# A change to a kernel

A Trainium2 kernel in raw Bass. Each change is traced through the code before it is run; then its result is given, and at the end why.

## The inputs

From the reference program:

~~~python
D_MODEL = 2048
BATCH = 1
SEQ = 1024
DEPTH = 1
CHUNK = 64
Q_BLOCK = 128
N_MIXERS = 4
BRANCH = D_MODEL
EPS = 1e-6
NEG_INF = -1e30
DIFF_V_DIM = 256
DIFF_HEADS = BRANCH // DIFF_V_DIM
DIFF_QK_DIM = DIFF_V_DIM // 2
BAND_HEAD_DIM = 64
BAND_HEADS = BRANCH // BAND_HEAD_DIM
BAND_PAST_CHUNKS = 8
BAND_PAST = BAND_PAST_CHUNKS * CHUNK
BAND_LEN = BAND_PAST + CHUNK
REL_CLIP = 256
FOX_HEAD_DIM = 128
FOX_HEADS = BRANCH // FOX_HEAD_DIM
POOL_WINDOWS = (2, 4, 8, 16)
POOL_GROUP = BRANCH // len(POOL_WINDOWS)
kernel_name = "hybrid_interleaved_streaming_encoder"
_drawn_inputs = setup_inputs
def setup_inputs(seed: int = 0) -> dict:
    key = jax.random.key(seed)
    ks = jax.random.split(key, 24)
    f32 = jnp.float32
    def nrm(k, shape, scale):
        return jax.random.normal(k, shape, f32) * scale
    D, W = D_MODEL, BRANCH
    return {
        "x": nrm(ks[0], (BATCH, SEQ, D), 1.0),
        "c": nrm(ks[1], (BATCH, D), 1.0),
        "ada_w": nrm(ks[2], (DEPTH, D, 3 * D), 0.5 * D ** -0.5),
        "ada_b": nrm(ks[3], (DEPTH, 3 * D), 0.02),
        "norm_pre": 1.0 + nrm(ks[4], (DEPTH, D), 0.05),
        "norm_post": 1.0 + nrm(ks[5], (DEPTH, D), 0.05),
        "diff_w_in": nrm(ks[6], (D, 4 * W), D ** -0.5),
        "diff_w_out": nrm(ks[7], (W, D), W ** -0.5),
        "diff_lambda_q1": nrm(ks[8], (DIFF_QK_DIM,), 0.1),
        "diff_lambda_k1": nrm(ks[9], (DIFF_QK_DIM,), 0.1),
        "diff_lambda_q2": nrm(ks[10], (DIFF_QK_DIM,), 0.1),
        "diff_lambda_k2": nrm(ks[11], (DIFF_QK_DIM,), 0.1),
        "diff_subln": 1.0 + nrm(ks[12], (DIFF_V_DIM,), 0.05),
        "band_w_in": nrm(ks[13], (D, 4 * W), D ** -0.5),
        "band_w_out": nrm(ks[14], (W, D), W ** -0.5),
        "band_rel_bias": nrm(ks[15], (BAND_HEADS, 2 * REL_CLIP + 1), 0.5),
        "fox_w_in": nrm(ks[16], (D, 4 * W + FOX_HEADS), D ** -0.5),
        "fox_w_out": nrm(ks[17], (W, D), W ** -0.5),
        "fox_forget_bias": 2.0 + nrm(ks[18], (FOX_HEADS,), 0.5),
        "pool_w_in": nrm(ks[19], (D, 2 * W), D ** -0.5),
        "pool_w_out": nrm(ks[20], (W, D), W ** -0.5),
        "pool_group_w": nrm(ks[21], (len(POOL_WINDOWS), POOL_GROUP, POOL_GROUP), POOL_GROUP ** -0.5),
        "pool_scale": 1.0 + nrm(ks[22], (W,), 0.1),
    }
def setup_inputs(seed=0):
    import zlib
    import numpy as np
    out = dict(_drawn_inputs(seed))
    spreads = {}
    factors = {'norm_pre': 3.249,
     'norm_post': 3.669,
     'diff_lambda_q1': 6.293,
     'diff_lambda_k1': 8.0,
     'diff_lambda_q2': 6.444,
     'diff_lambda_k2': 5.28,
     'diff_subln': 4.149}
    for name, (base, spread) in spreads.items():
        noise = np.random.default_rng([zlib.crc32(name.encode()), seed]).standard_normal(out[name].shape)
        drawn = base * np.exp(spread * noise) if base else spread * noise
        out[name] = __import__('jax').numpy.asarray(drawn.astype(out[name].dtype))
    for name, factor in factors.items():
        out[name] = (out[name] * factor).astype(out[name].dtype)
    return out
~~~

## The kernel

This version passes the check below. Parts that the changes do not touch are left out, as marked.

~~~python
from contextlib import ExitStack
import concourse.bass as bass
from concourse import mybir
F32 = mybir.dt.float32
F32R = mybir.dt.float32r
ALU = mybir.AluOpType
ACT = mybir.ActivationFunctionType
AX = mybir.AxisListType
P = 128
EPS = 1e-6
LAMBDA_INIT = 0.8 - 0.6
MASKED = -1e30
CHUNK = 64
def build(nc, x, c, ada_w, ada_b, norm_pre, norm_post, w_in, w_out, lq1, lk1, lq2, lk2, subln, out):
    _, SEQ, D = x.shape
    VD = subln.shape[0]
    HEADS = D // VD
    KT = D // P
    TT = SEQ // P
    HALF = SEQ // 2
    HT = HALF // P
# ... lines 22 to 25 left out
    LH = HEADS - 1
    UK = 4
    UNITS = KT // UK
    KP = KT // 2
    KB = KP // 2
    PARTS_IN = 4
    GP = PARTS_IN * HEADS
    NP = 7
    NA = GP * NP
    NALL = 2 * NA
# ... lines 36 to 38 left out
    P1, P2, P6, P5, P7, P3, P4 = range(NP)
    C11, C12, C22, C21 = range(4)
    BLOCK = {P2: C11, P7: C22, P3: C12, P4: C21}
    ORDER = (C11, C22, C12, C21)
    AT = {P2: 0, P7: 1, P3: 2, P4: 3}
    PART = (2, 0, 1, 3)
    SPREAD = [(2, 1)] * 4 + [(3, 1)] * 4
    assert sum(map(sum, SPREAD)) == PARTS_IN * NP and len(SPREAD) == NB
# ... lines 47 to 52 left out
    assert PREP0 + 4 * PREP < NA - 14
    GC = HALF
    GROUPS = D // GC
    OUTS = 2 * GROUPS * KT
    REG = OUTS - KT
    END = [(G + 1) * KT - 1 for G in range(2 * GROUPS)]
    STREAM = list(range(REG - KT)) + [u for k in range(KT) for u in (REG - KT + k, REG + k)]
# ... lines 60 to 71 stand in the diff
        def sem(name):
            return ctx.enter_context(nc.semaphore(name))
        base = [nc.sbuf_base]
        def at(name, shape, dt, where=None):
            size = 4
            for n in shape[1:]:
                size *= n
            off = base[0] if where is None else where[0]
            off = (off + 31) // 32 * 32
            t = nc.alloc_sbuf_tensor_at(name, shape, dt, offset=off)
            (base if where is None else where)[0] = off + size
            return t
# ... lines 84 to 99 left out
        rsx = at("rsx", [P, TT], F32)
        yss = at("yss", [P, HT, GROUPS], F32)
# ... lines 102 to 109 stand in the diff
        e1 = at("e1", [P, 2, KB, HALF], F32R)
        x1 = at("x1", [P, KP, TT, P], F32, [x1_at[0]])
        x2 = at("x2", [P, KP, TT, P], F32, [x1_at[0]])
        junk_at = [base[0]]
        blk.append(at("blk4", [P, 2, KB, HALF], F32R))
# ... lines 115 to 117 left out
        assert base[0] == hT_at[0] + 2 * KT * SEQ * 4
        ring_at = [base[0]]
        ring = at("ring", [P, RING, 2, KB, P], F32R)
        s_at = [base[0]]
        sums = at("sums", [P, 4, KB, P], F32)
        cc_at = [base[0]]
        cc = at("cc", [P, CCR, HALF], F32)
        cc_low = at("cc_low", [P, CCR, HALF], F32R, [cc_at[0]])
        mod_row = at("mod_row", [P, AC], F32, [cc_at[0]])
        tA = at("tA", [P, 4, HALF], F32, [cc_at[0] + HALF * 4])
        z5_at = [base[0]]
        x2s = at("x2s", [P, TT, D // 2], F32, [base[0]])
        blk.append(at("blk5", [P, 2, KB, HALF], F32R))
        blk.append(at("blk6", [P, 2, KB, HALF], F32R))
        k_sb = at("k_sb", [P, 4, SEQ], F32R, z5_at)
        v_sb = at("v_sb", [P, TT, 2, VD], F32R, z5_at)
        assert z5_at[0] == base[0]
        slotA = blk
        slotB = [e0, e1] + blk[:5]
        z6 = base[0]
        a_at = [z6]
        ada = at("ada", [P, 4, 2, AC], F32, a_at)
        h32_at = [a_at[0]]
        acc = at("acc", [P, 2, 2, AC], F32, a_at)
        h32 = at("h32", [P, 2, SEQ], F32, h32_at)
# ... lines 143 to 162 stand in the diff
        coef = at("coef", [P, 1], F32, z_at)
        oss = at("oss", [P, 1], F32, z_at)
# ... lines 165 to 175 stand in the diff
        w_raw = at("w_raw", [P, 4, UK, P], F32, s_at)
        ysq = at("ysq", [P, GC], F32, cc_at)
        wl_at = [cc_at[0]]
        y_sb = at("y_sb", [P, HT, D], F32, cc_at)
        x_sb = at("x_sb", [P, HT, D], F32, cc_at)
        wl_hi = at("wl_hi", [P, KT, GC], F32R, wl_at)
        wl_lo = at("wl_lo", [P, KT, GC], F32R, wl_at)
        for used in (base, a_at, b_at, z_at, cc_at, wl_at):
            assert used[0] <= nc.sbuf_usable_end, (used[0], nc.sbuf_usable_end)
        ps = ctx.enter_context(nc.psum_tensor("ps", [P, 8, HALF], F32))
        Y, OB, SC, VX = 2, 3, 4, 7
        def dram(name, shape):
            return nc.dram_tensor(name, shape, F32, kind="Internal").ap()
        d_dr = dram("d_dr", [GP, 4, P, HALF])
        h_dr = dram("h_dr", [NP, P, 2, KB, HALF])
        q_dr = dram("q_dr", [HEADS * 4, P, SEQ])
        k_dr = dram("k_dr", [HEADS * 4, P, SEQ])
        v_dr = dram("v_dr", [HEADS * SEQ, 2, VD])
        z_dr = dram("z_dr", [HEADS * 2, P, SEQ])
        oz_dr = dram("oz_dr", [2, KT, P, SEQ])
# ... lines 196 to 209 left out
        mod_sum_ok = sem("mod_sum_ok")
        xT_mm, h_ev, h_sum, h_hi = sem("xT_mm"), sem("h_ev"), sem("h_sum"), sem("h_hi")
# ... lines 212 to 217 stand in the diff
        prod, ev_a, ev_d = sem("prod"), sem("ev_a"), sem("ev_d")
        d_st = [sem(f"d_st{i}") for i in range(CCR)]
# ... lines 220 to 231 left out
        oz7_ok, y_moved = sem("oz7_ok"), sem("y_moved")
        oz_ld = [sem(f"oz_ld{i}") for i in range(2 * UNITS)]
        wo_in = [sem(f"wo_in{i}") for i in range(4)]
        wo_hi_ok, wo_split, wo_used = sem("wo_hi_ok"), sem("wo_split"), sem("wo_used")
        gpb_in, xh_in = sem("gpb_in"), sem("xh_in")
        last_done = sem("last_done")
        out_done, y_ok, yss_ok = sem("out_done"), sem("y_ok"), sem("yss_ok")
        yms_ok, yr1, yrs_ok, fin, out_st = sem("yms_ok"), sem("yr1"), sem("yrs_ok"), sem("fin"), sem("out_st")
# ... lines 240 to 243 left out
        def group_of(i):
            if i < GP:
                return i
            return PART[(i - GP) % PARTS_IN] * HEADS + (i - GP) // PARTS_IN
        def head_part(i):
            return (i - GP) // PARTS_IN, PART[(i - GP) % PARTS_IN]
# ... lines 250 to 298 left out
        def _(sp):
# ... lines 300 to 321 left out
            def load_raw(i):
                if i >= 2:
                    sp.wait_ge(w_ok, NP * (i - 2) + P4 + 1)
# ... lines 325 to 331 left out
            def load_partial(i, b):
                buf, old = buffer_of(i, b), before_in[i, b]
                if old[0] < GP:
# ... lines 335 to 340 left out
            def store(i, pi):
                h, part = head_part(i)
                b, o = BLOCK[pi], AT[pi]
                m, half = (0, 0, 1, 1)[b], (0, 1, 1, 0)[b]
                buf = buffer_of(i, b)
                tok = slice(half * HALF, (half + 1) * HALF)
                sp.wait_ge(*split_done(i, o))
                if part == 3:
                    sp.dma_start(z_dr[h * 2 + m, :, tok], cc[:, buf]).then_inc(stored[o], 32)
                    return
                for s, src in enumerate((ev[:, o], cc_low[:, buf])):
                    if part == 2:
                        dst = v_dr[h * SEQ + half * HALF:h * SEQ + (half + 1) * HALF].rearrange("(t p) s d -> p t s d", p=P)
                        sp.dma_start(dst[:, :, s, m * P:(m + 1) * P],
                                     src.rearrange("p (t d) -> p t d", t=HT).bitcast(F32)).then_inc(stored[o], 16)
                    else:
                        sp.dma_start((q_dr, k_dr)[part][h * 4 + m * 2 + s, :, tok], src.bitcast(F32)).then_inc(stored[o], 16)
            def load_qk(h, qb):
                a = h * NB + qb
                if qb == 0:
                    for e in range(4):
                        sp.wait_ge(stored[e], (h * 4 + 3) * 32)
# ... lines 363 to 369 stand in the diff
                sp.dma_start(k_sb[:, :, tok].bitcast(F32), k_dr[hd, :, tok].rearrange("s p n -> p s n")).then_inc(k_ld, 16)
            def load_v(h, qb):
# ... lines 372 to 377 left out
                sp.dma_start(v_sb[:, qb].bitcast(F32),
                             v_dr[h * SEQ + qb * P:h * SEQ + (qb + 1) * P]).then_inc(v_ld[qb % 2], 16)
# ... lines 380 to 410 left out
            def store_blk(z):
                j, y = divmod(z, NP)
                sp.wait_ge(h_lo_p, z + 1)
# ... lines 414 to 426 stand in the diff
                    load_raw(i + 2)
                if n >= 2 and (n - 2) % NP in BLOCK:
# ... lines 429 to 434 left out
                    sp.wait_ge(gp_cp, 1)
                    sp.dma_start(gp_dr[:, :], gpT[0:KT, :]).then_inc(gp_st, 16)
# ... lines 437 to 445 stand in the diff
            def slot(n):
                i, pi = divmod(n, NP)
                if n < NA + 2:
                    store_partial((n - 2) // NP, (n - 2) % NP)
                if n == NA + 1:
                    load_partial(GP, C22)
                if n == NA + 2:
# ... lines 453 to 458 stand in the diff
                    if w >= NA and w % NP in BLOCK and w == n - 1 - lag(w):
                        store(*divmod(w, NP))
                for w in (n - 5, n - 4):
                    if w >= NA and w % NP in BLOCK and w == n - 3 - lag(w):
                        f, b = w // NP, BLOCK[w % NP]
                        nxt = {C11: (f + 1, C12), C12: (f + 1, C21), C22: (f + 1, C22), C21: (f + 2, C11)}[b]
                        assert before_in[nxt] == (f, b) if nxt[0] < 2 * GP else True
                        if nxt[0] < 2 * GP:
                            load_partial(*nxt)
            def load_wo(n):
                if n < OUTS:
# ... lines 470 to 474 left out
                    sp.dma_start(w_raw[:, n % 4],
                                 w_out[k * P:(k + 1) * P, g * GC:(g + 1) * GC].rearrange("p (a c) -> p a c", c=P),
                                 ).then_inc(wo_in[n % 4], 16)
# ... lines 478 to 492 stand in the diff
                if n == NA + 26:
                    load_qk(0, 0)
                slot(n)
            n = NA + PARTS_IN * NP
            for h in range(1, HEADS):
                for qb in range(NB):
                    a = (h - 1) * NB + qb
# ... lines 500 to 508 stand in the diff
                        if n == NALL - 3:
                            for j in range(4):
# ... lines 511 to 516 stand in the diff
            OZ_AT = {(0, 1): (2, 0), (0, 2): (2, 1), (1, 1): (3, 0), (1, 2): (3, 1)}
            u = 4
            for qb in range(NB):
                load_v(LH, qb)
                for i in range(3):
# ... lines 522 to 524 left out
                    if (qb, i) in OZ_AT:
                        load_oz_first(*OZ_AT[qb, i])
                    if i == 0:
                        if qb + 1 < NB:
                            load_qk(LH, qb + 1)
                        if qb == 0:
                            for pi in (P3, P4):
                                store(2 * GP - 1, pi)
                        if qb >= NB - UNITS:
                            sp.wait_ge(oz_st, LH * NB * 32)
                            load_oz(1, 0, qb - NB + UNITS)
                        if qb == 3:
                            sp.wait_ge(prod, NALL)
# ... lines 538 to 540 left out
                        if qb == 0:
                            store_oz(LH - 1, NB - 1)
                        load_z(LH, qb)
# ... lines 544 to 551 stand in the diff
                r = (half * HT + t) * P
                if half:
                    for e in range(PARTS):
# ... lines 555 to 561 stand in the diff
            moved = u - 4
            last0 = END[GROUPS - 1]
            n = u
            for u in range(moved, REG):
                for _ in range(2 if u + 4 >= REG - KT else 1):
                    load_wo(n)
                    n += 1
# ... lines 569 to 575 stand in the diff
                    else:
                        load_x(0, e - UNITS)
# ... lines 578 to 587 left out
            sp.wait_ge(out_st, (HT + HT * PARTS) * 16)
        @block.gpsimd
        def _(pool):
# ... lines 591 to 600 left out
            for t in range(TT):
                col = slice(t, t + 1)
# ... lines 603 to 608 left out
            def add_w(i, which):
# ... lines 610 to 617 left out
                one, two = ((a21, a22), (sums[:, 0], a11), (a11, a21), (sums[:, 1], a12))[which]
                TTP(sums[:, which], one, two, ALU.add).then_inc(s_ok, 1)
# ... lines 620 to 638 left out
            def slot(n):
                i, pi = divmod(n, NP)
                if n - 1 >= NA and (n - 1) % NP in BLOCK:
                    f, fp = divmod(n - 1, NP)
                    h, part = head_part(f)
                    if part == 1:
# ... lines 645 to 647 left out
                        TTP(cc_low[:, buf], cc[:, buf], ev[:, o].bitcast(F32), ALU.subtract).then_inc(post_p, 1)
# ... lines 649 to 679 left out
        def _(act):
# ... lines 681 to 686 left out
            def high_w(m):
# ... lines 688 to 695 left out
                if m >= RING:
                    act.wait_ge(prod, m - RING + 1)
# ... lines 698 to 712 left out
            def modulate(y):
                js, q = divmod(y, 4)
                k, half = 2 * js + q // 2, q % 2
# ... lines 716 to 727 left out
            for j in range(4):
# ... lines 729 to 733 left out
                def high_h(y):
# ... lines 735 to 740 left out
                    A(slotA[(P1, P2, P3, P5, P7, P6, P4)[y]][:, 0, j], src, ACT.Copy).then_inc(h_hi, 1)
# ... lines 742 to 749 left out
            def first_out(n):
# ... lines 751 to 753 left out
                act.wait_ge(prod, n + 1)
                if uses[i, b] > 1:
                    act.wait_ge(d_st[buf], 16 * (uses[i, b] - 1))
                A(cc[:, buf], ps[:, bank_of(i, pi)], ACT.Copy, scale=-1.0 if pi == P4 else 1.0).then_inc(ev_a, 1)
# ... lines 758 to 778 left out
            def post_high(n):
# ... lines 780 to 782 left out
                if i > GP:
                    act.wait_ge(stored[o], 32 * (i - GP))
                src = cc[:, buffer_of(i, b)]
                if part == 2:
                    act.wait_ge(vt_mm, 4 * h + o + 1)
                    A(ev[:, o], ps[:, VX], ACT.Copy).then_inc(post_hi, 1)
                else:
                    act.wait_ge(*read_out(i, pi))
                    if part == 3:
                        A(evf[:, o], src, ACT.Tanh, scale=0.5).then_inc(post_hi, 1)
                    else:
                        A(ev[:, o], src, ACT.Copy, scale=QKSCALE if part == 0 else 1.0).then_inc(post_hi, 1)
            def slot_w(n):
                if n == NA:
                    first_out(NA - 1)
                if n + LOOK < NALL:
                    high_w(n + LOOK)
            def posts(n):
                for w in (n - 2, n - 1):
                    if w >= NA and w % NP in BLOCK and w == n - lag(w):
# ... lines 803 to 809 left out
                  bias=nmax[:, m:m + 1], accum_out=lsum[:, m:m + 1]).then_inc(exp_done, 1)
            def oz_high(h, qb):
# ... lines 812 to 818 stand in the diff
                        act.wait_ge(oz_st, a * 32)
                A(dst, ozf[:, :, :], ACT.Copy).then_inc(oz_hi_ok, 1)
            def aT_high(h, qb):
                for half, (b, e) in enumerate(halves(qb)):
                    act.wait_ge(t_done, turned(h * NB + qb, half))
                    A(aT_hi[:, b:e], ps[:, SC + half].rearrange("p (n c) -> p n c", c=P)[:, 0:e - b],
# ... lines 825 to 834 left out
            def split_next(u):
                n = u + 1
                if n < REG:
                    act.wait_ge(wo_in[POS[n] % 4], (POS[n] // 4 + 1) * 16)
                    if n < 2:
                        act.wait_ge(prod, NALL - 1)
# ... lines 841 to 843 left out
                if REG - KT <= n < REG:
# ... lines 845 to 848 left out
                    A(wl_hi[:, m - REG].rearrange("p (a c) -> p a c", c=P), w_raw[:, POS[m] % 4],
                      ACT.Copy).then_inc(wo_hi_ok, 1)
            for n in range(NA, NA + PARTS_IN * NP):
# ... lines 852 to 875 left out
            def y_square(G, t):
# ... lines 877 to 881 left out
                A(ysq[:, :], ps[:, OUT_BANK[t]], ACT.Square, accum_out=yss[:, t, G % GROUPS:G % GROUPS + 1]).then_inc(yss_ok, 1)
# ... lines 883 to 922 left out
        def _(dve):
            V = nc.vector
            TTV, STT = V.tensor_tensor, V.scalar_tensor_tensor
            dve.wait_ge(c_e, 1)
            V.tensor_scalar(cexp[:, :], cexp[:, :], 1.0, None, ALU.add).then_inc(c_ok, 1)
            dve.wait_ge(c_ok, 1)
            V.reciprocal(cexp[:, :], cexp[:, :]).then_inc(c_ok, 1)
            dve.wait_ge(c_ok, 2)
            TTV(cact[:, :], craw[:, :], cexp[:, :], ALU.mult).then_inc(c_ok, 1)
            dve.wait_ge(cols_t, 1)
            V.tensor_copy(cols[:, 0:R_LAM + 4], ps[:, OB, 0:R_LAM + 4]).then_inc(cols_ok, 1)
            dve.wait_ge(cols_ok, 1)
            TTV(lamp[:, 0:1], cols[:, R_LAM:R_LAM + 1], cols[:, R_LAM + 1:R_LAM + 2], ALU.mult).then_inc(lam_p, 1)
            TTV(lamp[:, 1:2], cols[:, R_LAM + 2:R_LAM + 3], cols[:, R_LAM + 3:R_LAM + 4], ALU.mult).then_inc(lam_p, 1)
            V.tensor_scalar(sub8[:, :], cols[:, R_SUB:R_SUB + 2], (1.0 - LAMBDA_INIT) / 2, None, ALU.mult).then_inc(cols_ok, 1)
            dve.wait_ge(lam_e, 1)
            TTV(lam[:, 2:3], lam[:, 1:2], lam[:, 0:1], ALU.subtract).then_inc(lam_ok, 1)
            dve.wait_ge(lam_ok, 1)
            V.tensor_scalar(lam[:, 3:4], lam[:, 2:3], -LAMBDA_INIT, None, ALU.add).then_inc(lam_ok, 1)
            def low_w(m):
# ... lines 943 to 947 left out
                TTV(ring[:, slot_, 1], src, ring[:, slot_, 0].bitcast(F32), ALU.subtract).then_inc(w_ok, 1)
# ... lines 949 to 964 left out
            for t in range(TT):
                dve.wait_ge(x_rs, t + 1)
                V.tensor_scalar(x1[:, :, t, :], x1[:, :, t, :], rsx[:, t:t + 1], None, ALU.mult).then_inc(x_sc, 1)
            for ch in range(4):
# ... lines 969 to 973 left out
                TTV(mod[:, k:k + 2], ps[:, SC, 0:2], cols[:, R_B + k:R_B + k + 2], ALU.add).then_inc(mod_sum_ok, 1)
# ... lines 975 to 979 left out
                def low_h(y):
# ... lines 981 to 983 left out
                    dst = slotA[(P1, P2, P3, P5, P7, P6, P4)[y]]
                    TTV(dst[:, 1, ch], src, dst[:, 0, ch].bitcast(F32), ALU.subtract).then_inc(h_lo_d, 1)
# ... lines 986 to 996 left out
            def first_out(n):
# ... lines 998 to 1000 left out
                dve.wait_ge(prod, n + 1)
                dve.wait_ge(ev_a, 4 * i + {P2: 1, P3: 2, P7: 3}[pi])
                if pi == P7:
                    STT(buf, bank, -1.0, buf, ALU.mult, ALU.subtract).then_inc(ev_d, 1)
                else:
                    TTV(buf, bank, buf, ALU.add).then_inc(ev_d, 1)
            def ada_row(w):
# ... lines 1008 to 1015 left out
                dst, src = acc[:, ch % 2, g % 2], ada[:, s % 4, w % 2]
# ... lines 1017 to 1022 left out
            def mod_cols(w):
                dve.wait_ge(mod_mm, w + 1)
                if w < 4:
                    k = 2 * (4 + w)
                    TTV(mod[:, k:k + 2], ps[:, OB, 0:2], cols[:, R_B + k:R_B + k + 2], ALU.add).then_inc(mod_sum_ok, 1)
# ... lines 1028 to 1032 left out
                else:
                    k = 2 * KT + 4 * (w - 4)
                    TTV(mod[:, k:k + 4], ps[:, OB, 0:4], cols[:, R_B + k:R_B + k + 4], ALU.add).then_inc(mod_ok, 1)
# ... lines 1036 to 1039 left out
            for n in range(NA):
# ... lines 1041 to 1049 left out
                if n == ADA0 + 16 * MODS + 6:
                    dve.wait_ge(gp_mm, 1)
                    V.tensor_copy(gpT[0:KT, :], ps[0:KT, OB, 0:P]).then_inc(gp_cp, 1)
                if 0 <= n - SCALE0 < TT:
# ... lines 1054 to 1056 left out
                    V.tensor_scalar(x2[:, :, t, :], x2[:, :, t, :], rsx[:, t:t + 1], None, ALU.mult).then_inc(x_sc, 1)
# ... lines 1058 to 1060 left out
            def take(n):
# ... lines 1062 to 1064 left out
                dve.wait_ge(prod, n + 1)
                if pi in (P1, P6, P5, P4):
                    dve.wait_ge(d_ld[buffer_of(i, b)], 16 * loads[i, b])
                else:
                    dve.wait_ge(ev_d, 3 * GP + NP * (i - GP) + {P2: P1, P7: P5, P3: P6}[pi] + 1)
# ... lines 1070 to 1096 left out
            def posts(n):
                for w in (n - 2, n - 1):
                    if w >= NA and w % NP in BLOCK and w == n - lag(w):
                        post_low(w)
            def maxes(h, qb, m):
# ... lines 1102 to 1105 left out
                V.memset(ps[0:CHUNK, bank + qb // HT, qb % HT * P + CHUNK:(qb % HT + 1) * P], MASKED).then_inc(masked, 1)
                dve.wait_ge(masked, a * 2 + m + 1)
                V.tensor_reduce(out=nmax[:, m:m + 1], in_=ps[:, bank:bank + 2].rearrange("p b n -> p (b n)")[:, 0:n],
                                axis=AX.X, op=ALU.max, negate=True).then_inc(max_done, 1)
            def out_scale(h, qb):
# ... lines 1111 to 1114 left out
                V.tensor_scalar(o_sb[:, :], ps[:, OB, 0:VD], ofac[:, 0:1], None, ALU.mult).then_inc(o_ok, 1)
            def gate(h, qb):
# ... lines 1117 to 1121 left out
                for m in range(2):
                    i = STT(ozf[:, m], ps[:, OB, VD + m * P:VD + (m + 1) * P], sub8[:, m:m + 1],
                            z_sb[:, m], ALU.mult, ALU.mult)
                i.then_inc(ozf_ok, 1)
            def oz_low(h, qb):
# ... lines 1127 to 1134 stand in the diff
            def combine(h, qb):
                a = h * NB + qb
                n = (qb + 1) * P
                dve.wait_ge(exp_done, a * 2 + 2)
                V.reciprocal(rinv[:, :], lsum[:, :]).then_inc(rinv_ok, 1)
# ... lines 1140 to 1144 left out
            def aT_low(h, qb):
                for half, (b, e) in enumerate(halves(qb)):
                    dve.wait_ge(at_hi_ok, turned(h * NB + qb, half))
                    TTV(aT_lo[:, b:e], ps[:, SC + half].rearrange("p (n c) -> p n c", c=P)[:, 0:e - b],
# ... lines 1149 to 1151 left out
            for n in range(NA, NA + PARTS_IN * NP):
# ... lines 1153 to 1155 left out
            n = NA + PARTS_IN * NP
# ... lines 1157 to 1183 left out
            def y_scale(G, t):
                half, g = G // GROUPS, G % GROUPS
# ... lines 1186 to 1198 stand in the diff
                dve.wait_ge(yss_ok, G * HT + tiles.stop)
                V.tensor_reduce(out=yms[:, tiles], in_=yss[:, tiles, :], axis=AX.X, op=ALU.add).then_inc(yms_ok, 1)
            def finish(half, t):
# ... lines 1202 to 1213 stand in the diff
                    STT(r, y, yrs[:, t:t + 1], r, ALU.mult, ALU.add).then_inc(fin, 1)
            def split_next(u):
                n = u + 1
                if n < REG:
                    dve.wait_ge(wo_hi_ok, POS[n] + 1)
                    TTV(w_lo[:, n % 2], w_raw[:, POS[n] % 4], w_hi[:, n % 2].bitcast(F32),
                        ALU.subtract).then_inc(wo_split, 1)
                if REG - KT <= n < REG:
                    m = n + KT
                    dve.wait_ge(wo_hi_ok, POS[m] + 1)
                    if m == REG:
                        dve.wait_ge(out_st, HT * 16)
                    TTV(wl_lo[:, m - REG].rearrange("p (a c) -> p a c", c=P), w_raw[:, POS[m] % 4],
                        wl_hi[:, m - REG].rearrange("p (a c) -> p a c", c=P).bitcast(F32),
                        ALU.subtract).then_inc(wo_split, 1)
            def tiles_done(u):
# ... lines 1230 to 1232 left out
                if u == END[GROUPS - 1] + 1:
                    y_rms(GROUPS - 1, slice(0, HT))
# ... lines 1235 to 1237 left out
            for qb in range(NB):
                n0, n1, n2 = SLOTS[qb]
                last = (LH, qb - 1) if qb else (LH - 1, NB - 1)
# ... lines 1241 to 1246 left out
                out_scale(*last)
# ... lines 1248 to 1253 left out
                gate(*last)
                combine(LH, qb)
                oz_low(*last)
# ... lines 1257 to 1271 left out
            gate(LH, NB - 1)
            oz_low(LH, NB - 1)
# ... lines 1274 to 1283 stand in the diff
                y_scale(2 * GROUPS - 1, t)
                finish(1, t)
        @block.tensor
        def _(pe):
            MM, TR = nc.tensor.matmul, nc.tensor.transpose
# ... lines 1289 to 1293 left out
            def x_turn(y):
                js, q = divmod(y, 4)
                k, half = 2 * (js % 4) + q // 2, q % 2
# ... lines 1297 to 1309 left out
                for t in range(HT):
                    i = TR(ps[:, X_BANK[q] if js < 4 else VX, t * P:(t + 1) * P], src[:, k, half * HT + t], ident[:, :])
# ... lines 1312 to 1327 left out
            def three(dst, a_hi, a_lo, b_hi, b_lo, start, stop):
                MM(dst, a_hi, b_hi, start=start, stop=False, skip_group_check=True)
                MM(dst, a_hi, b_lo, start=False, stop=False, skip_group_check=True)
                return MM(dst, a_lo, b_hi, start=False, stop=stop, skip_group_check=True)
            def begin(j):
                for pi in EARLY_PRODUCTS:
# ... lines 1334 to 1336 left out
                    three(ps[:, bank_of(0, pi)], ring[:, pi, 0, j], ring[:, pi, 1, j],
# ... lines 1338 to 1349 left out
            def product(n):
                i, pi = divmod(n, NP)
                pe.wait_ge(w_ok, n + 1)
                if pi == P1 and i >= 2:
                    pe.wait_ge(*read_out(i - 2, P4))
                elif pi == P2 and i:
                    pe.wait_ge(*read_out(i - 1, P3))
                elif pi == P6:
                    pe.wait_ge(*read_out(i, P1))
                elif pi == P5:
                    pe.wait_ge(*read_out(i, P2))
# ... lines 1361 to 1364 left out
                elif pi == P4:
                    pe.wait_ge(*read_out(i, P7))
                if n == NP:
                    pe.wait_ge(*read_out(0, P3))
                if i == 0:
# ... lines 1370 to 1376 stand in the diff
                                 at_[:, 0, j], at_[:, 1, j], first and j == 0, j == KB - 1)
                last.then_inc(prod, 1)
            for n in range(NA):
# ... lines 1380 to 1393 left out
            def slot(n):
                if n - 2 >= NA and (n - 2) % NP in BLOCK:
# ... lines 1396 to 1401 left out
            def v_turn(i, pi):
# ... lines 1403 to 1407 left out
                for t in range(HT):
                    last = TR(ps[:, VX, t * P:(t + 1) * P], cc[:, buffer_of(i, b), t * P:(t + 1) * P], ident[:, :])
                last.then_inc(vt_mm, 1)
            def scores(h, qb, m):
# ... lines 1412 to 1423 left out
                for b in range(0, n, HALF):
                    e = min(b + HALF, n)
                    dst = ps[:, bank + b // HALF, 0:e - b]
                    last = three(dst, q_sb[:, 2 * m], q_sb[:, 2 * m + 1], k_sb[:, 2 * m, b:e], k_sb[:, 2 * m + 1, b:e], True, True)
                last.then_inc(s_done, 1)
            def turn(h, qb):
                a = h * NB + qb
                pe.wait_ge(comb_done, a + 1)
                for b in range(qb + 1):
                    last = TR(ps[:, SC + b // HT, (b % HT) * P:(b % HT + 1) * P], prob[:, 0, b * P:(b + 1) * P], ident[:, :])
                    if b == qb or b == HT - 1:
                        last.then_inc(t_done, 1)
            def weighted(h, qb):
# ... lines 1437 to 1440 left out
                for b in range(qb + 1):
                    if b % HT == 0:
                        pe.wait_ge(at_done, turned(a, b // HT))
                    last = three(ps[:, OB, 0:VD], aT_hi[:, b], aT_lo[:, b], v_sb[:, b, 0], v_sb[:, b, 1], b == 0, b == qb)
                last.then_inc(pv_done, 1)
            def o_turn(h, qb):
                a = h * NB + qb
                pe.wait_ge(o_ok, a + 1)
                for m in range(2):
                    last = TR(ps[:, OB, VD + m * P:VD + (m + 1) * P], o_sb[:, m * P:(m + 1) * P], ident[:, :])
                last.then_inc(oT_done, 1)
            def before(a):
                return divmod(a - 1, NB)
            for n in range(NA, NA + PARTS_IN * NP):
                slot(n)
            n = NA + PARTS_IN * NP
# ... lines 1457 to 1472 left out
            def tick(u):
                G, k = divmod(u, KT)
                half = G // GROUPS
                if G % GROUPS == 0 and k % UK == 0:
                    pe.wait_ge(oz_ld[half * UNITS + k // UK], 2 * 16)
                if G % GROUPS == 0 and k == KT - 2:
                    pe.wait_ge(oz7_ok, (half + 1) * HT)
                pe.wait_ge(wo_split, POS[u] + 1)
                b_hi = w_hi[:, u % 2].rearrange("p a c -> p (a c)")
                b_lo = w_lo[:, u % 2].rearrange("p a c -> p (a c)")
                for t in range(HT):
                    if u == 0:
                        if t == 0:
                            pe.wait_ge(ev_d, 3 * GP + NP * GP)
# ... lines 1487 to 1493 stand in the diff
            u = 0
            for qb in range(NB):
# ... lines 1496 to 1513 left out
            for t in range(HT):
                pe.wait_ge(y_ok, (2 * GROUPS - 2) * HT + t + 1)
                tok = slice((HT + t) * P, (HT + t + 1) * P)
# ... lines 1517 to 1523 stand in the diff
def kernel(**inputs):
    import numpy as _np
# ... lines 1526 to 1538 left out
~~~

## The check

Each version is built for the chip and then run in the instruction-level simulator with its race detector on. The run must end, and the outputs must be finite and agree with the reference within bounds. A version can fail by a data race, a semaphore race, a deadlock, NaN or inf, wrong values, a read of memory that it has not written, or a refusal by the build. The simulator fills memory that was never written with NaN and refuses most reads of bytes that still belong to an earlier tile.

## Change 1, to the kernel above

~~~diff
--- before.py
+++ after.py
@@ -60,12 +60,13 @@
     POS = {u: n for n, u in enumerate(STREAM)}
     SLOTS = [(1, 1, 1), (1, 1, 1), (1, 1, 1), (1, 1, 1), (1, 1, 2), (2, 2, 2), (2, 2, 2), (2, 2, 2)]
     assert sum(map(sum, SLOTS[:HT])) + SLOTS[HT][0] < KT - 2
-    PARTS = 4
+    PARTS = UNITS
     EARLY = 2
     OUT_BANK = (0, 1, 2, 7)
     X_BANK = (3, 5, 6, 7)
     EARLY_PRODUCTS = (0, 1, 3)
     ADA_RING = 6
+    assert GC == UK * P
     assert END[EARLY] >= sum(map(sum, SLOTS)) > END[EARLY - 1]
     ctx = ExitStack()
     with ctx:
@@ -102,8 +103,6 @@
         yms = at("yms", [P, HT], F32)
         yrs = at("yrs", [P, HT], F32)
         hT_at = [(base[0] + 31) // 32 * 32]
-        tail_at = [hT_at[0]]
-        late_at = [hT_at[0]]
         blk = [at(f"blk{i}", [P, 2, KB, HALF], F32R) for i in range(4)]
         x1_at = [base[0]]
         e0 = at("e0", [P, 2, KB, HALF], F32R)
@@ -143,20 +142,23 @@
         b_at = [z6]
         tB = at("tB", [P, 4, HALF], F32, b_at)
         stg = at("stg", [P, 2, 2, HALF], F32R, b_at)
+        e2_at = [z6]
+        e2 = at("e2", [P, 2, KB, HALF], F32R, e2_at)
         z_at = [z6]
         prob_at = [z6]
         prob = at("prob", [P, 2, SEQ], F32, z_at)
         aT_hi = at("aT_hi", [P, NB, P], F32R, prob_at)
         aT_lo = at("aT_lo", [P, NB, P], F32R, prob_at)
-        ev_at = [z_at[0]]
-        ev = at("ev", [P, 4, HALF], F32R, z_at)
-        evf = at("evf", [P, 4, HALF], F32, ev_at)
         q_sb = at("q_sb", [P, 4, P], F32R, z_at)
         z_sb = at("z_sb", [P, 2, P], F32, z_at)
         o_sb = at("o_sb", [P, VD], F32, z_at)
         osq = at("osq", [P, VD], F32, z_at)
         ozf = at("ozf", [P, 2, P], F32, z_at)
         oz = at("oz", [P, 2, 2, P], F32R, z_at)
+        assert z_at[0] == e2_at[0]
+        ev_at = [z_at[0]]
+        ev = at("ev", [P, 4, HALF], F32R, z_at)
+        evf = at("evf", [P, 4, HALF], F32, ev_at)
         nmax = at("nmax", [P, 2], F32, z_at)
         lsum = at("lsum", [P, 2], F32, z_at)
         rinv = at("rinv", [P, 2], F32, z_at)
@@ -165,11 +167,12 @@
         oms = at("oms", [P, 1], F32, z_at)
         orr = at("orr", [P, 1], F32, z_at)
         ofac = at("ofac", [P, 1], F32, z_at)
-        hT_hi = at("hT_hi", [P, KT, SEQ], F32R, tail_at)
-        yx_at = [tail_at[0]]
-        hT_lo = at("hT_lo", [P, KT, SEQ], F32R, tail_at)
-        yx = at("yx", [P, KT, SEQ], F32, yx_at)
-        x_late = at("x_late", [P, KT, SEQ], F32, late_at)
+        PLACES = ((4, 5), (0, 1), (2, 3), (6, 7))
+        place = [[hT_at[0] + q * UK * SEQ * 4 for q in two] for two in PLACES]
+        hT_hi = [at(f"hT_hi{j}", [P, UK, SEQ], F32R, [place[j][0]]) for j in range(UNITS)]
+        hT_lo = [at(f"hT_lo{j}", [P, UK, SEQ], F32R, [place[j][1]]) for j in range(UNITS)]
+        yx = [at(f"yx{j}", [P, UK, SEQ], F32, [place[j][1]]) for j in range(UNITS)]
+        x_late = [at(f"x_late{j}", [P, UK, SEQ], F32, [place[j][0]]) for j in range(UNITS)]
         w_hi = at("w_hi", [P, 2, UK, P], F32R, ring_at)
         w_lo = at("w_lo", [P, 2, UK, P], F32R, ring_at)
         gpb = at("gpb", [P, D], F32, ring_at)
@@ -212,6 +215,7 @@
         h_lo_p, h_lo_d = sem("h_lo_p"), sem("h_lo_d")
         stg_st = [sem("stg_st0"), sem("stg_st1")]
         blk_in = [sem(f"blk_in{i}") for i in range(NP)]
+        blk_late = sem("blk_late")
         gp_ok, gp_mm, gp_cp, gp_st = sem("gp_ok"), sem("gp_mm"), sem("gp_cp"), sem("gp_st")
         raw_in = [sem("raw_in0"), sem("raw_in1")]
         s_ok, w_hi_ok, w_ok = sem("s_ok"), sem("w_hi_ok"), sem("w_ok")
@@ -363,7 +367,7 @@
                 if a > 0:
                     sp.wait_ge(s_done, a * 2)
                 else:
-                    sp.wait_ge(prod, NA)
+                    sp.wait_ge(prod, NA + (PARTS_IN - 1) * NP)
                 tok = slice(qb * P, (qb + 1) * P)
                 hd = slice(h * 4, h * 4 + 4)
                 sp.dma_start(q_sb[:, :, :].bitcast(F32), q_dr[hd, :, tok].rearrange("s p n -> p s n")).then_inc(q_ld, 16)
@@ -414,13 +418,14 @@
                 op = (P1, P2, P3, P5, P7, P6, P4)[y]
                 sp.dma_start(h_dr[op, :, :, j], stg[:, z % 2].bitcast(F32)).then_inc(stg_st[z % 2], 16)
             def load_blk(op):
-                if op < 2:
+                if op in (P1, P2, P4):
                     for e in range(2):
                         sp.wait_ge(stg_st[e], 16 * 14)
                     sp.wait_ge(xT_mm, 32)
                 else:
                     sp.wait_ge(prod, NA - NP + op - 1)
-                sp.dma_start(slotB[op][:, :, :, :].bitcast(F32), h_dr[op]).then_inc(blk_in[op], 16)
+                dst = e2 if op == P4 else slotB[op]
+                sp.dma_start(dst[:, :, :, :].bitcast(F32), h_dr[op]).then_inc(blk_in[op], 16)
             for n in range(NA):
                 i, pi = divmod(n, NP)
                 if pi == P3:
@@ -437,9 +442,9 @@
                 j, r = divmod(n - PREP0 - 5, PREP)
                 if 0 <= j < 4 and r < NP:
                     store_blk(j * NP + r)
-                if n in (NA - 22, NA - 20):
-                    load_blk((n - NA + 22) // 2)
-                if n > NA - 6:
+                if n in (NA - 22, NA - 20, NA - 18):
+                    load_blk((P1, P2, P4)[(n - NA + 22) // 2])
+                if NA - 6 < n < NA - 1:
                     load_blk(n - NA + 7)
                 if NA - 3 <= n < NA - 1:
                     load_partial(GP, (C11, C12)[n - NA + 3])
@@ -453,6 +458,9 @@
                     load_partial(GP, C21)
                 if n == NA + 3:
                     load_partial(GP + 1, C11)
+                if n == NA + 10:
+                    sp.wait_ge(prod, NA - 2)
+                    sp.dma_start(slotB[P4][:, :, :, :].bitcast(F32), h_dr[P4]).then_inc(blk_late, 16)
                 if pi == P3 and i + 2 < 2 * GP:
                     load_raw(i + 2)
                 for w in (n - 3, n - 2):
@@ -478,15 +486,15 @@
             def load_oz(half, s, j):
                 tok = slice(half * HALF, (half + 1) * HALF)
                 kts = slice(j * UK, min((j + 1) * UK, KT - 2))
-                sp.dma_start((hT_hi, hT_lo)[s][:, kts, tok].bitcast(F32),
+                sp.dma_start((hT_hi, hT_lo)[s][j][:, 0:kts.stop - kts.start, tok].bitcast(F32),
                              oz_dr[s, kts, :, tok].rearrange("k p n -> p k n")).then_inc(oz_ld[half * UNITS + j], 16)
             def load_oz_first(j, s):
                 if (j, s) == (UNITS - 1, 1):
                     sp.wait_ge(w_ok, NALL)
                 else:
-                    at_product = {(0, 1): 0, (1, 1): 1, (0, 0): 2, (1, 0): 3, (2, 0): 4, (3, 0): 5, (2, 1): 6}[j, s]
+                    at_product = 2 * j + s
                     sp.wait_ge(prod, NALL - NP + at_product + 1)
-                if (j, s) == (0, 1):
+                if (j, s) == (0, 0):
                     sp.wait_ge(oz_st, ((LH - 1) * NB + HT) * 32)
                 load_oz(0, s, j)
             for n in range(NA, NA + PARTS_IN * NP):
@@ -500,9 +508,8 @@
                     load_v(h - 1, qb)
                     load_qk(*divmod(a + 1, NB))
                     if a + 1 == LH * NB:
+                        load_oz_first(0, 0)
                         load_oz_first(0, 1)
-                        load_oz_first(1, 1)
-                        load_oz_first(0, 0)
                     for _ in range(sum(SPREAD[qb])):
                         slot(n)
                         n += 1
@@ -511,6 +518,7 @@
                                 load_wo(j)
                     if a + 1 == LH * NB:
                         load_oz_first(1, 0)
+                        load_oz_first(1, 1)
                     load_z(h - 1, qb)
                     if a:
                         store_oz(*before(a))
@@ -544,8 +552,9 @@
             def load_x(half, t):
                 r = (half * HT + t) * P
                 if half:
-                    sp.dma_start(x_late[:, :, t * P:(t + 1) * P],
-                                 x[0, r:r + P, :].rearrange("p (k c) -> p k c", c=P)).then_inc(xh_in, 16)
+                    for j in range(UNITS):
+                        sp.dma_start(x_late[j][:, :, t * P:(t + 1) * P],
+                                     x[0, r:r + P, j * GC:(j + 1) * GC].rearrange("p (k c) -> p k c", c=P)).then_inc(xh_in, 16)
                 else:
                     sp.dma_start(x_sb[:, t], x[0, r:r + P, :]).then_inc(xh_in, 16)
             def store_out(half, t):
@@ -555,7 +564,7 @@
                         sp.wait_ge(fin, HT + t * PARTS + e + 1)
                         kts = slice(e * KT // PARTS, (e + 1) * KT // PARTS)
                         sp.dma_start(out[0, r:r + P, kts.start * P:kts.stop * P].rearrange("p (k c) -> p k c", c=P),
-                                     x_late[:, kts, t * P:(t + 1) * P]).then_inc(out_st, 16)
+                                     x_late[e][:, :, t * P:(t + 1) * P]).then_inc(out_st, 16)
                 else:
                     sp.wait_ge(fin, t + 1)
                     sp.dma_start(out[0, r:r + P, :], x_sb[:, t]).then_inc(out_st, 16)
@@ -569,7 +578,7 @@
                 e = (u - moved - 3 - HT) // 2
                 if (u - moved - 3 - HT) % 2 == 0 and 0 <= e < UNITS + HT:
                     if e == 0:
-                        sp.wait_ge(y_moved, HT)
+                        sp.wait_ge(y_moved, EARLY * HT)
                         sp.wait_ge(oz7_ok, NB)
                     if e < UNITS:
                         load_oz(1, 1, e)
@@ -812,7 +821,7 @@
                 a = h * NB + qb
                 act.wait_ge(ozf_ok, a + 1)
                 if h == LH:
-                    dst = hT_hi[:, KT - 2:KT, qb * P:(qb + 1) * P]
+                    dst = hT_hi[UNITS - 1][:, UK - 2:UK, qb * P:(qb + 1) * P]
                 else:
                     dst = oz[:, 0]
                     if a:
@@ -1127,8 +1136,8 @@
                 a = h * NB + qb
                 dve.wait_ge(oz_hi_ok, a + 1)
                 if h == LH:
-                    kts, tok = slice(KT - 2, KT), slice(qb * P, (qb + 1) * P)
-                    TTV(hT_lo[:, kts, tok], ozf[:, :, :], hT_hi[:, kts, tok].bitcast(F32),
+                    kts, tok = slice(UK - 2, UK), slice(qb * P, (qb + 1) * P)
+                    TTV(hT_lo[UNITS - 1][:, kts, tok], ozf[:, :, :], hT_hi[UNITS - 1][:, kts, tok].bitcast(F32),
                         ALU.subtract).then_inc(oz7_ok, 1)
                 else:
                     TTV(oz[:, 1], ozf[:, :, :], oz[:, 0].bitcast(F32), ALU.subtract).then_inc(oz_ok, 1)
@@ -1186,13 +1195,13 @@
                 if G == 0 and t == 0:
                     dve.wait_ge(gpb_in, 16)
                 dve.wait_ge(yss_ok, G * HT + t + 1)
-                kts, tok = slice(g * GC // P, (g + 1) * GC // P), slice(t * P, (t + 1) * P)
+                tok = slice(t * P, (t + 1) * P)
                 if G < EARLY:
-                    dst = yx[:, kts, HALF + t * P:HALF + (t + 1) * P]
+                    dst = yx[g][:, :, HALF + t * P:HALF + (t + 1) * P]
                 elif half == 0:
                     dst = y_sb[:, t, g * GC:(g + 1) * GC].rearrange("p (k c) -> p k c", c=P)
                 else:
-                    dst = yx[:, kts, tok]
+                    dst = yx[g][:, :, tok]
                 TTV(dst, ps[:, OUT_BANK[t]].rearrange("p (k c) -> p k c", c=P),
                     gpb[:, g * GC:(g + 1) * GC].rearrange("p (k c) -> p k c", c=P), ALU.mult).then_inc(y_ok, 1)
             def y_rms(G, tiles):
@@ -1202,12 +1211,11 @@
                 dve.wait_ge(yrs_ok, 1 + half * (t + 1))
                 dve.wait_ge(y_ok, (half + 1) * GROUPS * HT - (HT - 1 - t if half else 0))
                 if t == 0:
-                    dve.wait_ge(xh_in, (half + 1) * HT * 16)
+                    dve.wait_ge(xh_in, (HT + half * HT * UNITS) * 16)
                 if half:
                     tok = slice(t * P, (t + 1) * P)
                     for e in range(PARTS):
-                        kts = slice(e * KT // PARTS, (e + 1) * KT // PARTS)
-                        y, r = yx[:, kts, tok], x_late[:, kts, tok]
+                        y, r = yx[e][:, :, tok], x_late[e][:, :, tok]
                         STT(r, y, yrs[:, t:t + 1], r, ALU.mult, ALU.add).then_inc(fin, 1)
                 else:
                     y, r = y_sb[:, t], x_sb[:, t]
@@ -1274,10 +1282,11 @@
             for v in range(u + 2, REG):
                 split_next(v)
                 if v < u + 2 + HT:
-                    t, n = v - u - 2, EARLY * GC // P
+                    t = v - u - 2
                     dve.wait_ge(y_ok, EARLY * HT)
-                    V.tensor_copy(y_sb[:, t, 0:n * P].rearrange("p (k c) -> p k c", c=P),
-                                  yx[:, 0:n, HALF + t * P:HALF + (t + 1) * P]).then_inc(y_moved, 1)
+                    for g in range(EARLY):
+                        V.tensor_copy(y_sb[:, t, g * GC:(g + 1) * GC].rearrange("p (k c) -> p k c", c=P),
+                                      yx[g][:, :, HALF + t * P:HALF + (t + 1) * P]).then_inc(y_moved, 1)
                 tiles_done(v)
             for t in range(HT):
                 y_rms(2 * GROUPS - 1, slice(t, t + 1))
@@ -1370,7 +1379,11 @@
                     pe.wait_ge(h_lo_d, 3 * NP + start_low(pi))
                 if i == GP:
                     pe.wait_ge(blk_in[pi], 16)
+                if i == GP + PARTS_IN - 1 and pi == P4:
+                    pe.wait_ge(blk_late, 16)
                 at_ = (slotA if i < GP else slotB)[pi]
+                if GP <= i < GP + PARTS_IN - 1 and pi == P4:
+                    at_ = e2
                 first = pi in (P1, P2, P5)
                 for j in range(KB - 1 if n in EARLY_PRODUCTS else 0, KB):
                     last = three(ps[:, bank_of(i, pi)], ring[:, n % RING, 0, j], ring[:, n % RING, 1, j],
@@ -1487,7 +1500,7 @@
                     elif k == 0:
                         pe.wait_ge(y_ok, (G - 1) * HT + t + 1)
                     tok = slice((half * HT + t) * P, (half * HT + t + 1) * P)
-                    last = three(ps[:, OUT_BANK[t]], hT_hi[:, k, tok], hT_lo[:, k, tok], b_hi, b_lo, k == 0, k == KT - 1)
+                    last = three(ps[:, OUT_BANK[t]], hT_hi[k // UK][:, k % UK, tok], hT_lo[k // UK][:, k % UK, tok], b_hi, b_lo, k == 0, k == KT - 1)
                     if k == KT - 1 and t < HT - 1:
                         last.then_inc(out_done, 1)
                 last.then_inc(wo_used, 1)
@@ -1517,7 +1530,7 @@
                 for k in range(KT):
                     if t == 0:
                         pe.wait_ge(wo_split, POS[REG + k] + 1)
-                    last = three(ps[:, OUT_BANK[t]], hT_hi[:, k, tok], hT_lo[:, k, tok], wl_hi[:, k], wl_lo[:, k], k == 0, k == KT - 1)
+                    last = three(ps[:, OUT_BANK[t]], hT_hi[k // UK][:, k % UK, tok], hT_lo[k // UK][:, k % UK, tok], wl_hi[:, k], wl_lo[:, k], k == 0, k == KT - 1)
                 last.then_inc(last_done, 1)
 _INS = ["x", "c", "ada_w", "ada_b", "norm_pre", "norm_post", "diff_w_in", "diff_w_out", "diff_lambda_q1",
         "diff_lambda_k1", "diff_lambda_q2", "diff_lambda_k2", "diff_subln"]
~~~

### Trace

1. Hunks in diff order.
- Constants: `PARTS = UNITS` (4, as before), `assert GC == UK * P`.
- `tail_at` and `late_at` are removed.
- A new tensor `e2` sits at z6; `ev`/`evf` move after `oz`; `assert z_at[0] == e2_at[0]`.
- `hT_hi`, `hT_lo`, `yx`, `x_late` become four tensors each, placed by `PLACES`.
- New semaphore `blk_late`.
- `load_qk` first wait changes from NA to `NA + (PARTS_IN - 1) * NP`.
- `load_blk` gives P4 the buffer `e2` and moves its trip to NA-18; a second P4 load comes at NA+10.
- `load_oz`, `load_oz_first` and their call order change.
- `load_x`, `store_out`, `y_moved` and `xh_in` counts change.
- ACT and DVE last-head writes, `y_scale`, `finish` and the move copy are reindexed.
- PE picks `e2` for three P4 products, waits on `blk_late`, and reindexes hT.

2. Numbers: KT=16, HALF=512, HT=4, UK=4, UNITS=4, KB=4, NP=7, GP=32, NA=224, NALL=448, NB=8, LH=7. A block is 2·4·512·4 = 16384 bytes. The region from `hT_at` is 2·16·1024·4 = 131072 bytes, eight places. Places 0..3 are blk0..3, 4 is e0, 5 is e1, 6 is blk4, 7 belongs to the left-out lines 115-117.

3. Does the new assert hold? From z6: prob 8192, q_sb 2048, z_sb, o_sb, osq, ozf 1024 each, oz 2048. The sum is 16384, and e2 is 2·4·512·4 = 16384. All are multiples of 32, so it holds. `ev` (8192) follows, so `nmax` keeps its old offset and the total does not grow. `aT_hi` and `aT_lo` (4096 each) stay inside prob.

4. Is z6 free when e2 is loaded at n = NA-18? The aliases there are ada, tB (8192) and stg (8192). `op in (P1, P2, P4)` makes SP wait `stg_st[e]` ≥ 16·14, that is all 28 stores. Each store waited `h_lo_p`, whose subtraction follows the high part and its source. So stg is finished, and tB's readers, as far as printed, are those steps. ada lies under tB and stg, so it was dead before them. The index `(P1, P2, P4)[(n - NA + 22) // 2]` at NA-18 gives item 2, P4.

5. Now the moved `ev` at z6+16384..24576. It meets acc or h32, if AC is 512 as tA's offset of `HALF * 4` past mod_row suggests. Could ACT's first `post_high` overwrite h32 early? It runs for products ≥ NA behind read-outs of them, and PE passes P1 of i=GP only after `blk_in[P1]`, which follows all stg stores. Those stores follow the sums that read h32. acc was consumed by the mod matmuls, earlier in PE's in-order stream. The chain orders both.

6. Remaining loads: `NA - 6 < n < NA - 1` gives ops 2..5. Op 2 writes blk0 after prod NA-6 (phase-A P1 done), op 5 writes blk3 after prod NA-3 (P5 done). P4's real block is blk4, which phase A reads as slotA[4], product P7 = NA-3, complete at prod NA-2. The load at NA+10 waits exactly `prod, NA - 2`. h_dr[P4] is complete because SP passed the `stg_st` waits.

7. PE side. P4 products are n = NA+6, NA+13, NA+20 on e2 (i = 32, 33, 34), then NA+27 (i = 35) on blk4 behind `blk_late` 16. The first e2 read waits `blk_in[P4]` through `if i == GP`. Later i fall to slotB without a wait, but PE is in order after NA+27. e2's last read ends at prod NA+21.

8. Who overwrites e2 next? `load_qk(0, 0)` writes q_sb, and waits prod ≥ NA+21: exact. z_sb is loaded later by the same SP, after that wait. prob, o_sb, osq, ozf and oz follow PE scores(0,0), placed after product NA+27. Could the stronger wait deadlock? At n = NA+26 SP already waits `stored[e]` ≥ 96, which needs the P4 result of i=34, product NA+20. Nothing new is demanded.

9. Tail places. `at_product = 2 * j + s`: (0,0) → P1, place 4 = e0; (0,1) → P2, e1; (1,0) → P6, blk0; (1,1) → P5, blk1; (2,0) → P7, blk2; (2,1) → P3, blk3; (3,0) → P4, place 6 = blk4. All match slotB. (3,1) keeps place 7 and the `w_ok, NALL` wait. The `oz_st` wait moved to (0,0), now the first call. Before SP's last four slots the demand falls from prod 444 to 443; after them it is 445, unchanged. (3,0) waits 448, in the LH loop after all slots were issued.

10. `oz_high(LH, 0)` now writes place 6, still read by product 447, where the old code wrote place 3. Is it ordered? ACT waits `ozf_ok`, DVE's gate depends on head-7 transposes, and PE issued those after all 448 products. The Trainium skill states matmuls complete in program order. This orders it. `oz_low` writes the same place-7 bytes as before.

11. Early y: yx[0], yx[1] at token half 1 sit in places 5 and 1. They are written after u = 15 and moved later. The copy increments `y_moved` twice per t, total 8, and SP waits `EARLY * HT` = 8 before load_oz(1,1,·). The copies fall on the same four trips, so the count arrives. finish(0) reads y_sb after xh_in 64, whose loads SP issued after that wait.

12. `load_x(1,t)`: four DMAs of [128, 4, 128], 16 increments each; the total is 64 + 4·4·16 = 320 = `(HT + half * HT * UNITS) * 16`. For half 0 the threshold stays 64. The lines that call it for half 1 are left out; x_late still aliases the first token half of hT_hi, as before. The last half's yx[g] is token half 0 of hT_lo[g], read only by G < 4. `fin` stays four per t, and `out_st` stays (4+16)·16.

13. Operands: ACT's destination [128,2,128] matches ozf; the DVE slices `UK - 2:UK` match; hT[k//4][:, k%4, tok] spans 0..3. load_oz for j=3 fills 0:2 and `oz7_ok` covers 2:4. One more semaphore is added; the total is not printed in full. Uses of `tail_at` in left-out lines are not visible.

14. Weighing: no printed line fails. The riskiest access is the e2 buffer under q_sb, closed by `sp.wait_ge(prod, NA + (PARTS_IN - 1) * NP)`; next is ACT's write into place 6, closed by PE order. Left over are unseen neighbours of z6 and the semaphore total. The forecast is a pass.

Verdict before the run: it passes the check (chance of passing: 88 in 100).

### Result

The version passed the check. It also gave the right result on a Trainium2 chip.

## Why change 1 passed

A near version read memory that it had not written, or went out of bounds:

~~~text
RuntimeError: Attempt to read data for sbuf tensor e2_97 (id: 54) accessed memory that's potentially conflicting with
  - ev_101 (line 82, 
~~~

From that version to this one:

~~~diff
--- before.py
+++ after.py
@@ -143,5 +143,6 @@
         tB = at("tB", [P, 4, HALF], F32, b_at)
         stg = at("stg", [P, 2, 2, HALF], F32R, b_at)
-        e2 = at("e2", [P, 2, KB, HALF], F32R, [z6])
+        e2_at = [z6]
+        e2 = at("e2", [P, 2, KB, HALF], F32R, e2_at)
         z_at = [z6]
         prob_at = [z6]
@@ -149,7 +150,4 @@
         aT_hi = at("aT_hi", [P, NB, P], F32R, prob_at)
         aT_lo = at("aT_lo", [P, NB, P], F32R, prob_at)
-        ev_at = [z_at[0]]
-        ev = at("ev", [P, 4, HALF], F32R, z_at)
-        evf = at("evf", [P, 4, HALF], F32, ev_at)
         q_sb = at("q_sb", [P, 4, P], F32R, z_at)
         z_sb = at("z_sb", [P, 2, P], F32, z_at)
@@ -158,4 +156,8 @@
         ozf = at("ozf", [P, 2, P], F32, z_at)
         oz = at("oz", [P, 2, 2, P], F32R, z_at)
+        assert z_at[0] == e2_at[0]
+        ev_at = [z_at[0]]
+        ev = at("ev", [P, 4, HALF], F32R, z_at)
+        evf = at("evf", [P, 4, HALF], F32, ev_at)
         nmax = at("nmax", [P, 2], F32, z_at)
         lsum = at("lsum", [P, 2], F32, z_at)
@@ -366,5 +368,5 @@
                     sp.wait_ge(s_done, a * 2)
                 else:
-                    sp.wait_ge(prod, NA)
+                    sp.wait_ge(prod, NA + (PARTS_IN - 1) * NP)
                 tok = slice(qb * P, (qb + 1) * P)
                 hd = slice(h * 4, h * 4 + 4)
@@ -1378,8 +1380,8 @@
                 if i == GP:
                     pe.wait_ge(blk_in[pi], 16)
-                if i == GP + PARTS_IN and pi == P4:
+                if i == GP + PARTS_IN - 1 and pi == P4:
                     pe.wait_ge(blk_late, 16)
                 at_ = (slotA if i < GP else slotB)[pi]
-                if GP <= i < GP + PARTS_IN and pi == P4:
+                if GP <= i < GP + PARTS_IN - 1 and pi == P4:
                     at_ = e2
                 first = pi in (P1, P2, P5)
~~~

The place most likely to break is the start of z6, where `e2` takes 16384 bytes while phase B still reads it. `ev`, or `evf` on the same bytes, is written for every product in `BLOCK` from NA on, and `e2` is read as late as product NA+20, so the two must not share bytes. Here `prob`, `q_sb`, `z_sb`, `o_sb`, `osq`, `ozf` and `oz` add up to exactly 16384 bytes, `assert z_at[0] == e2_at[0]` checks this, and `ev` starts behind them.

In the near version `ev` followed `prob` directly, at z6+8192 to z6+16384, which is the upper half of `e2`. Its message names a read of `e2_97` against `ev_101`, just that pair.

Moving `ev` puts `q_sb` under `e2`. `sp.wait_ge(prod, NA + (PARTS_IN - 1) * NP)` makes the first `q_sb` load wait for prod 245, and the last `e2` read is product 244. That holds because the P4 product of i = 35 reads `blk4`, behind `blk_late`. With the old wait on NA, the load could be issued at NA+26 with no printed wait on `prod` for the last `e2` product itself, only indirect ones such as through `stored`. That variant was not run. The rule comes from the code and the message: an operand's bytes belong to one tensor from its load to its last read.

The trace in hindsight. The forecast was right. Steps 3, 7 and 8 decided it: the 16384-byte sum, the three P4 products on `e2` at NA+6, NA+13 and NA+20, and the wait for prod NA+21. Step 3 gave the offset of `ev` but did not say that `ev` under `e2` would clash; the near run shows it. Step 4 rests on left-out lines for the readers of `tB` and for `ada`, and step 5 guesses `AC`. The pass settles in the check the doubts on z6's neighbours, the semaphore total and unseen uses of `tail_at`; the chip run gave the right result.

To carry over. When a buffer is laid over a scratch area by address, list every tensor that falls inside its bytes with first write and last read. When one is moved out, check the wait of whichever tensor slides into its place.
